# A change to a kernel

A Trainium2 kernel in Tile. Each change is traced through the code before it is run; then its result is given, and at the end why.

## The inputs

From the reference program:

~~~python
D_MODEL = 1024
BATCH = 1
SEQ = 2048
DEPTH = 2
CHUNK = 64
PLE_DIM = 256
N_A = DEPTH // 2
N_B = DEPTH - N_A
POOL_WINDOWS = (2, 4, 8, 16)
N_POOL_GROUPS = len(POOL_WINDOWS)
POOL_GROUP_DIM = D_MODEL // N_POOL_GROUPS
POOL_WMAX = max(POOL_WINDOWS)
SB_HEADS = 16
SB_HEAD_DIM = D_MODEL // SB_HEADS
SB_SCALE = SB_HEAD_DIM ** -0.5
Q_BLOCK = 128
EPS = 1e-6
kernel_name = "yoco_pool_stickbreaking_hybrid"
_drawn_inputs = setup_inputs
def setup_inputs(seed: int = 0) -> dict:
    key = jax.random.key(seed)
    ks = jax.random.split(key, 20)
    D, C = D_MODEL, POOL_GROUP_DIM
    f32 = jnp.float32
    def nrm(k, shape, fan_in, gain=1.0):
        return jax.random.normal(k, shape, f32) * (gain * fan_in ** -0.5)
    def gain(k, shape):
        return 1.0 + 0.05 * jax.random.normal(k, shape, f32)
    return {
        "x": jax.random.normal(ks[0], (BATCH, SEQ, D), f32),
        "p": jax.random.normal(ks[1], (DEPTH, BATCH, SEQ, PLE_DIM), f32),
        "a_norm": gain(ks[2], (N_A, D)),
        "a_w_in": nrm(ks[3], (N_A, D, 2 * D), D),
        "a_w_group": nrm(ks[4], (N_A, N_POOL_GROUPS, C, C), C),
        "a_scale": gain(ks[5], (N_A, D)),
        "a_w_out": nrm(ks[6], (N_A, D, D), D, 0.5),
        "kv_norm": gain(ks[7], (D,)),
        "w_kv": nrm(ks[8], (D, 2 * D), D),
        "k_norm": gain(ks[9], (SB_HEAD_DIM,)),
        "b_norm": gain(ks[10], (N_B, D)),
        "b_w_in": nrm(ks[11], (N_B, D, 2 * D), D),
        "b_q_norm": gain(ks[12], (N_B, SB_HEAD_DIM)),
        "b_w_out": nrm(ks[13], (N_B, D, D), D, 0.5),
        "ple_w": nrm(ks[14], (DEPTH, PLE_DIM, D), PLE_DIM, 0.5),
        "ple_gate_w": nrm(ks[15], (DEPTH, D, D), D),
    }
def setup_inputs(seed=0):
    import zlib
    import numpy as np
    out = dict(_drawn_inputs(seed))
    spreads = {}
    factors = {'a_norm': 3.169,
     'a_scale': 4.426,
     'kv_norm': 6.002,
     'k_norm': 8.0,
     'b_norm': 5.954,
     'b_q_norm': 8.0}
    for name, (base, spread) in spreads.items():
        noise = np.random.default_rng([zlib.crc32(name.encode()), seed]).standard_normal(out[name].shape)
        drawn = base * np.exp(spread * noise) if base else spread * noise
        out[name] = __import__('jax').numpy.asarray(drawn.astype(out[name].dtype))
    for name, factor in factors.items():
        out[name] = (out[name] * factor).astype(out[name].dtype)
    return out
~~~

## The kernel

This version passes the check below. Parts that the changes do not touch are left out, as marked.

~~~python
from contextlib import ExitStack
import concourse.bass as bass
import concourse.tile as tile
from concourse import mybir
from concourse._compat import with_exitstack
from concourse.masks import make_identity
F32 = mybir.dt.float32
F32R = mybir.dt.float32r
AF = mybir.ActivationFunctionType
ALU = mybir.AluOpType
AX = mybir.AxisListType
P = 128
D = 1024
S = 2048
KT = D // P
NH = 16
HD = 64
PLE = 256
W5 = 512
NSUB = S // W5
EPS = 1e-6
WIN = (2, 4, 8, 16)
HALO = 16
def f(ap):
    return ap.bitcast(F32)
@with_exitstack
def trunk_kernel(ctx, tc, x, p, a_norm, a_w_in, a_w_group, a_scale, a_w_out, kv_norm, w_kv,
                 k_norm, b_norm, b_w_in, b_q_norm, b_w_out, ple_w, ple_gate_w, out):
    nc = tc.nc
    V, A, G, T = nc.vector, nc.scalar, nc.gpsimd, nc.tensor
    cp = ctx.enter_context(tc.tile_pool(name="cp", bufs=1))
    dram = ctx.enter_context(tc.tile_pool(name="dram", bufs=1, space=bass.MemoryType.DRAM))
    ident = cp.tile([P, P], F32, name="ident")
    make_identity(nc, ident)
    ones = cp.tile([P, 1], F32, name="ones")
    V.memset(ones, 1.0)
    neghalf = cp.tile([P, 8], F32, name="neghalf")
    V.memset(neghalf, -0.5)
    rcnt = cp.tile([P, 4, HALO], F32, name="rcnt")
# ... lines 40 to 43 left out
    g_a = cp.tile([P, KT], F32, name="g_a")
    gains = cp.tile([P, 3 * KT], F32, name="gains")
    g_s, g_b, g_kv = (gains[:, i * KT : (i + 1) * KT] for i in range(3))
    gqk = cp.tile([P, 1], F32, name="gqk")
    qscale = cp.tile([P, NSUB * 4, NH], F32, name="qscale")
    r2all = cp.tile([P, NSUB, 4], F32, name="r2all")
    r2s = [r2all[:, s, :] for s in range(NSUB)]
    x2d = [[dram.tile([P, W5], F32, name=f"x2d{s}_{o}") for o in range(KT)] for s in range(NSUB)]
    x2p = [[dram.tile([P, 2, W5], F32, name=f"x2p{s}_{o}") for o in range(KT)] for s in range(NSUB)]
    zd = [[dram.tile([P, W5], F32, name=f"zd{s}_{o}") for o in range(KT)] for s in range(NSUB)]
    qd = [[dram.tile([P, 2, W5], F32, name=f"qd{s}_{m}") for m in range(NH // 2)] for s in range(NSUB)]
    kd = [[dram.tile([P, 2, W5], F32, name=f"kd{s}_{m}") for m in range(NH // 2)] for s in range(NSUB)]
    vd = [[dram.tile([8, P, 4, P], F32, name=f"vd{s}_{b}") for b in range(2)] for s in range(NSUB)]
    ve = [[dram.tile([4, W5], F32, name=f"ve{s}_{b}") for b in range(2)] for s in range(NSUB)]
    wod = [dram.tile([P, 2, 2, 4, P], F32, name=f"wod{o}") for o in range(KT)]
    wgd = [dram.tile([P, 2, 2, 4, P], F32, name=f"wgd{o}") for o in range(KT)]
    wzd = [dram.tile([P, 2, 2, 4, P], F32, name=f"wzd{o}") for o in range(KT)]
    wld = [dram.tile([P, 2, 2, P], F32, name=f"wld{o}") for o in range(KT)]
    wtd = {(kind, t, k): dram.tile([P, W5], F32, name=f"wt_{kind}{t}_{k}")
           for kind in "qkv" for t in (1, 2, 3, 4) for k in range(4)}
    def rsqrt_mean(out_ap, ss, n, pool, tag):
        w = ss.shape[-1]
        ms = pool.tile([P, w], F32, tag=tag + "ms", name="ms")
        G.tensor_scalar(out=ms, in0=ss, scalar1=1.0 / n, scalar2=EPS, op0=ALU.mult, op1=ALU.add)
        G.tensor_tensor(out=out_ap, in0=ms, in1=neghalf[:, 0:w], op=ALU.pow)
    state = {"w": 0, "first": True, "u": 0, "d": 0}
    split_once = {}
    def load_w(pools, src, kts, c0, n, gain=None, kept=None, stay=lambda ins: ins):
# ... lines 72 to 75 left out
        for k0 in range(0, kts, kk):
            state["u"] += 1
            pr = wpairs[state["u"] % 2].tile([P, 2, kk, n], F32R, tag="wpair", name="wpair")
# ... lines 79 to 82 left out
            raw = io.tile([P, kk, n], F32, tag="io", name="wraw")
# ... lines 84 to 94 left out
            if kept is not None:
                d = split_once[kept, c0, k0] = dram.tile([P, 2, kk, n], F32, name=f"{kept}_{c0}_{k0}")
                nc.sync.dma_start(out=d, in_=f(pr))
        return units
    def load_block(pools, src, base, gain, kind, block):
        wpairs = pools
        units = []
        for k in range(4):
            state["u"] += 1
            pr = wpairs[state["u"] % 2].tile([P, 2, 1, W5], F32R, tag="wpair", name="wpair")
            units.append(pr)
            raw = io.tile([P, W5], F32, tag="io", name="wraw")
            if block in (1, 2, 3, 4):
                nc.sync.dma_start(out=raw, in_=wtd[kind, block, k])
                A.copy(out=pr[:, 0, 0], in_=raw)
                state["w"] += 1
                (G if state["w"] % 2 else V).tensor_tensor(out=pr[:, 1, 0], in0=raw, in1=f(pr[:, 0, 0]),
                                                           op=ALU.subtract)
            else:
                row, half = {"11": (0, 0), "21": (4, 0), "22": (4, 1)}[block]
                col = base + (half ^ (kind == "v")) * W5
                nc.sync.dma_start(out=raw, in_=src[(row + k) * P : (row + k + 1) * P, col : col + W5])
                g = gain[:, row + k : row + k + 1]
                A.activation(out=pr[:, 0, 0], in_=raw, func=AF.Identity, scale=g)
                V.scalar_tensor_tensor(out=pr[:, 1, 0], in0=raw, scalar=g, in1=f(pr[:, 0, 0]),
                                       op0=ALU.mult, op1=ALU.subtract)
        return units
    def wst(units, kt, hl, c0, n=P):
        kk = units[0].shape[2]
        return units[kt // kk][:, hl, kt % kk, c0 : c0 + n]
    def product(pss_, units, acts, c0s, order=None, beside=(), begin=True, end=True):
        beside = iter(beside)
        order = order or range(len(acts))
        for kt in order:
            for ps, c0 in zip(pss_, c0s):
                T.matmul(ps, wst(units, kt, 0, c0), acts[kt][:, 0], start=(begin and kt == order[0]), stop=False)
                T.matmul(ps, wst(units, kt, 0, c0), acts[kt][:, 1], start=False, stop=False)
                T.matmul(ps, wst(units, kt, 1, c0), acts[kt][:, 0], start=False,
                         stop=(end and kt == order[-1]))
            next(beside, None)
        for _ in beside:
            pass
    io = ctx.enter_context(tc.tile_pool(name="io", bufs=10))
    act = ctx.enter_context(tc.tile_pool(name="act", bufs=22))
    wboth = ctx.enter_context(tc.tile_pool(name="wboth", bufs=6))
    psboth = ctx.enter_context(tc.tile_pool(name="psboth", bufs=2, space=bass.MemoryType.PSUM))
    def pair(nm):
        return act.tile([P, 2, W5], F32R, tag="act", name=nm)
    def load_q(c, h):
        qa = io.tile([P, W5], F32R, tag="io", name="qa")
        qb = io.tile([P, W5], F32R, tag="io", name="qb")
        rows = qd[c][h // 2][h % 2 * HD : (h % 2 + 1) * HD]
        for l in range(2):
            nc.sync.dma_start(out=f(qa)[l * HD : (l + 1) * HD], in_=rows[:, l])
            nc.sync.dma_start(out=f(qb)[(1 - l) * HD : (2 - l) * HD], in_=rows[:, l])
        return qa, qb
    def load_k(kc, h):
        kk = io.tile([P, W5], F32R, tag="io", name="kk")
        rows = kd[kc][h // 2][h % 2 * HD : (h % 2 + 1) * HD]
        for l in range(2):
            nc.sync.dma_start(out=f(kk)[l * HD : (l + 1) * HD], in_=rows[:, l])
        return kk
    def load_v(kc, h):
        vv = io.tile([P, 4, P], F32R, tag="io", name="vv")
        nc.sync.dma_start(out=f(vv), in_=vd[kc][h // 8][h % 8])
        return vv
    def stored(src):
        units = []
        for u in [src[:, 0], src[:, 1]] if len(src.shape) == 5 else [src]:
            pr = wboth.tile([P, 2, u.shape[2], P], F32R, tag="wpair", name="wpair")
            nc.sync.dma_start(out=f(pr), in_=u)
            units.append(pr)
        return units
    early = {"v": [], "s": []}
    with ExitStack() as st:
        wpair = st.enter_context(tc.tile_pool(name="wpair", bufs=6))
        wp = (wpair, wboth)
        t2 = st.enter_context(tc.tile_pool(name="t2", bufs=2))
        psd = st.enter_context(tc.tile_pool(name="psd", bufs=4, space=bass.MemoryType.PSUM))
        pst = st.enter_context(tc.tile_pool(name="pst", bufs=2, space=bass.MemoryType.PSUM))
        def dense():
            state["d"] += 1
            return (psd if state["d"] % 3 else psboth).tile([P, W5], F32, tag="psd", name="psd")
        def turned():
            return pst.tile([P, 4, P], F32, tag="pst", name="pst")
        def tmp(nm):
            return t2.tile([P, W5], F32, tag="tmp", name=nm, bufs=8)
        hp = st.enter_context(tc.tile_pool(name="hp", bufs=1))
        halo = [[hp.tile([P, HALO], F32, name=f"halo{o}_{i}") for i in range(2)] for o in range(KT)]
        for o in range(KT):
            V.memset(halo[o][0], 0.0)
        def bcast(r, nm, rb=None):
            ps = turned()
            for j in range(4):
                ins = T.transpose(ps[:, j, :], r[:, j : j + 1].to_broadcast([P, P]), ident)
                if j == 0:
                    tc.keep_in_program_order(ins)
            if rb is None:
                rb = t2.tile([P, W5], F32, tag="rb", name="rb" + nm, bufs=1)
            A.copy(out=rb, in_=ps.rearrange("q j t -> q (j t)"))
            return rb
        def split(pr, src, lo):
            A.copy(out=pr[:, 0], in_=src)
            lo.tensor_tensor(out=pr[:, 1], in0=src, in1=f(pr[:, 0]), op=ALU.subtract)
        late = []
        def settle():
            while late:
                late.pop(0)()
        chunk = [{"zs": {}, "m": {}, "fold": {}} for _ in range(NSUB)]
        def load_x(s, q):
            xs = chunk[s].setdefault("xs", [])
            xs.append([])
            for jp in range(2):
                xin = io.tile([P, 2, 2 * P], F32, tag="io", name="xin")
                t0 = s * W5 + jp * 2 * P
                ins = nc.sync.dma_start(
                    out=xin, in_=x[0, t0 : t0 + 2 * P, q * 2 * P : (q + 1) * 2 * P].rearrange("(j q) n -> q j n", q=P))
                if s:
                    tc.keep_in_program_order(ins)
                xs[q].append(xin)
        def prep(s):
            stay = (lambda ins: ins) if s else tc.keep_in_program_order
            xs, col = chunk[s]["xs"], chunk[s].setdefault("x", [])
            parts = t2.tile([P, 4, 4], F32, tag="parts", name="parts")
            def squares(q):
                for j in range(4):
                    stay(A.activation(out=tmp("junk")[:, 0 : 2 * P], in_=xs[q][j // 2][:, j % 2, :], func=AF.Square,
                                      accum_out=parts[:, q, j : j + 1]))
            def norm():
                r = t2.tile([P, 4], F32, tag="rx", name="rx")
                s2 = t2.tile([P, 2, 4], F32, tag="s2x", name="s2x")
                ss = t2.tile([P, 4], F32, tag="ssx", name="ssx")
                V.tensor_tensor(out=s2, in0=parts[:, 0:2], in1=parts[:, 2:4], op=ALU.add)
                V.tensor_tensor(out=ss, in0=s2[:, 0], in1=s2[:, 1], op=ALU.add)
                rsqrt_mean(r, ss, D, t2, "x")
                chunk[s]["r"] = r
# ... lines 231 to 252 left out
        def load_first(g):
            srcr = a_w_in[0].rearrange("(k q) n -> q k n", q=P)
            wz0["c0"] = D + g * 256
            for q in range(4):
                load_x(0, q)
                raw = (t2.tile([P, 2, 256], F32, tag="t4", name="wraw", bufs=3) if q < 3
                       else io.tile([P, 2, 256], F32, tag="io", name="wraw"))
                (nc.sync if q else nc.scalar).dma_start(out=raw, in_=srcr[:, 2 * q : 2 * q + 2, wz0["c0"] : wz0["c0"] + 256])
                wz0["raw"].append(raw)
        def first_weights(q):
            raw = wz0["raw"][q]
            state["u"] += 1
            pr = wp[state["u"] % 2].tile([P, 2, 2, 256], F32R, tag="wpair", name="wpair")
# ... lines 266 to 272 left out
            def store():
                d = split_once["wi", wz0["c0"], 2 * q] = dram.tile([P, 2, 2, 256], F32, name=f"wz0_{q}")
                nc.sync.dma_start(out=d, in_=f(pr))
# ... lines 276 to 281 left out
            def behind():
                for kt in range(KT):
                    next(lead, None)
                    if kt == 4:
                        wg.extend(load_w(wp, a_w_group[0, 3], 2, 0, 256, stay=tc.keep_in_program_order))
                    if kt > 2:
                        next(folded, None)
                    yield
                yield from folded
# ... lines 291 to 299 left out
                def load(raw=raw, p0=p0):
                    nc.sync.dma_start(
                        out=raw.rearrange("q e (k n) -> q (e k) n", k=2),
                        in_=a_w_in[0].rearrange("(k q) n -> q k n", q=P)[:, p0 : p0 + 4, g * 256 : (g + 1) * 256])
                load()
            return raws, wg
        def fold(g, raws, wg):
            units = chunk[0].setdefault("wu", {})[g] = []
            wts = []
            def across(i):
                pt = turned()
                for ct in range(2):
                    for e in range(2):
                        T.transpose(pt[:, 2 * ct + e, :], raws[i][:, e, ct * P : (ct + 1) * P], ident)
                wt = pair("wt")
                split(wt, pt.rearrange("q j t -> q (j t)"), V)
                wts.append(wt)
            def mapped(i):
# ... lines 318 to 327 left out
                pr = wp[state["u"] % 2].tile([P, 2, 2, 256], F32R, tag="wpair", name="wpair")
# ... lines 329 to 334 left out
                d = split_once["wi", g * 256, 2 * i] = dram.tile([P, 2, 2, 256], F32, name=f"wu_{g}_{i}")
# ... lines 336 to 364 left out
        def run_u(s, g, wu):
# ... lines 366 to 368 left out
            for k in range(2):
                o = 2 * g + k
                ub = t2.tile([P, HALO + W5], F32, tag="ub", name="ub", bufs=2)
# ... lines 372 to 375 left out
                while sh < win:
                    nx = t2.tile([P, HALO + W5], F32, tag="us", name="us", bufs=2)
# ... lines 378 to 384 left out
                if s == 0:
                    t0 = t2.tile([P, HALO], F32, tag="t0", name="t0")
# ... lines 387 to 393 left out
                else:
                    split(pr, po, V)
        def whole(prs, nm, place=None):
            ts = []
            for pr in prs:
                ts.append((place or tmp)(nm))
                G.tensor_tensor(out=ts[-1], in0=f(pr[:, 0]), in1=f(pr[:, 1]), op=ALU.add)
            return ts
# ... lines 402 to 416 left out
        def residual(s, ts, pss2):
            ck = chunk[s]
            for t, ps in zip(ts, pss2):
                V.tensor_tensor(out=t, in0=ps, in1=t, op=ALU.add)
            for t in ts:
                pr = pair("x1")
                split(pr, t, V)
                ck.setdefault("x1", []).append(pr)
        def fetch_p(s):
            chunk[s]["pin"] = pin = [io.tile([P, 2, PLE], F32, tag="io", name="pin") for _ in range(2)]
            for e in range(2):
                t0 = s * W5 + e * 2 * P
                nc.sync.dma_start(out=pin[e], in_=p[0, 0, t0 : t0 + 2 * P, :].rearrange("(j q) n -> q j n", q=P))
        def load_p(s):
            pin, col = chunk[s].pop("pin"), []
            for k in range(2):
                pt = turned()
                for j in range(4):
                    T.transpose(pt[:, j, :], pin[j // 2][:, j % 2, k * P : (k + 1) * P], ident)
                pr = pair("ple")
                split(pr, pt.rearrange("q j t -> q (j t)"), V)
                col.append(pr)
            chunk[s]["p"] = col
        def run_g(s, b, wg, wl):
# ... lines 441 to 445 left out
            def turning():
                for kt in range(KT):
                    if kt in (3, 6) and s % 2 == 0:
                        next(chunk[s]["nxt"], None)
                    yield
# ... lines 451 to 464 left out
            for k in range(2):
# ... lines 466 to 468 left out
                if o:
                    na = t2.tile([P, W5], F32, tag="acc", name="acc")
# ... lines 471 to 473 left out
        def norm2(s):
            ck = chunk[s]
            if "r2" not in ck:
                ps = turned()
                for j in range(4):
                    T.matmul(ps[:, 0, j : j + 1], ck["acc"][:, j * P : (j + 1) * P], ones, start=True, stop=True)
                ss = t2.tile([P, 4], F32, tag="ssx", name="ss2")
                A.copy(out=ss, in_=ps[:, 0, 0:4])
                rsqrt_mean(r2s[s], ss, D, t2, "x")
                ck["r2"] = r2s[s]
        def rj(s, j):
            return chunk[s]["r2"][:, j : j + 1]
        def out_tile(kind, s, b, j):
            if kind == "v" and s == NSUB - 1 and b:
                both = f(pair("vl"))
                chunk[s].setdefault("vl", {})[j] = both[:, 1]
                return both[:, 0]
            return t2.tile([P, W5], F32, tag="tmp", name="vr" if kind == "v" else "qs", bufs=8)
        couple = [{"banks": {}, "sums": {}, "next": {}} for _ in range(NSUB // 2)]
        clock, todo, lag = [0], [], []
        def later(k, fn):
            todo.append((clock[0] + k, fn))
        def tick():
            clock[0] += 1
            for item in [t for t in todo if t[0] <= clock[0]]:
                todo.remove(item)
                item[1]()
            if lag and lag[0][0] <= clock[0]:
                lag.pop(0)[1]()
        def load_left(e, name, ks):
            cp_ = couple[e // 2]
            for k in ks:
                pr = pair(name)
                src = x2p[e + 1][4 + k] if name == "a22" else x2p[e][k + (4 if name == "a12" else 0)]
                nc.sync.dma_start(out=f(pr), in_=src)
                cp_.setdefault(name, []).append(pr)
        def fetch(s, o):
            t = io.tile([P, W5], F32, tag="io", name="xsum")
            nc.sync.dma_start(out=t, in_=x2d[s][o])
            return t
        def put(e, name, t, lo):
            pr = pair(name)
            split(pr, t, lo)
            couple[e // 2].setdefault(name, []).append(pr)
        def sum12(e, k):
            a21, a22, a11 = fetch(e + 1, k), fetch(e + 1, 4 + k), fetch(e, k)
            G.tensor_tensor(out=a22, in0=a21, in1=a22, op=ALU.add)
            put(e, "s1", a22, V)
            V.tensor_tensor(out=a11, in0=a22, in1=a11, op=ALU.subtract)
            put(e, "s2", a11, G)
        def sum4(e, k):
            s2, a12 = couple[e // 2]["s2"][k], fetch(e, 4 + k)
            G.tensor_tensor(out=a12, in0=a12, in1=f(s2[:, 0]), op=ALU.subtract)
            V.tensor_tensor(out=a12, in0=a12, in1=f(s2[:, 1]), op=ALU.subtract)
            put(e, "s4", a12, G)
        def sum3(e, k):
            a11, a21 = fetch(e, k), fetch(e + 1, k)
            G.tensor_tensor(out=a11, in0=a11, in1=a21, op=ALU.subtract)
            put(e, "s3", a11, V)
        def run_block(e, kind, block, ws):
# ... lines 534 to 537 left out
            for i in range(4):
# ... lines 539 to 550 left out
                first, second = int(kind == "v"), int(kind != "v")
                if block == "11":
                    A.copy(out=sums[i], in_=ps)
                elif block == 2:
                    V.tensor_tensor(out=sums[i], in0=ps, in1=sums[i], op=ALU.add)
                elif block == 1:
                    V.tensor_tensor(out=nexts[i], in0=ps, in1=sums[i], op=ALU.add)
                elif block == "21":
                    final(kind, e, first, i, ps, None)
                elif block == "22":
                    final(kind, e, second, i, ps, sums[i])
                elif block == 3:
                    final(kind, e + 1, second, i, ps, nexts[i])
                else:
                    final(kind, e + 1, first, i, ps, sums[i])
                if kind != "q" and block in (3, 4) and i % 2 and "nxt" in chunk[e + 1]:
                    next(chunk[e + 1]["nxt"], None)
                tick()
        def final(kind, s, b, j, ps, more):
            t = out_tile(kind, s, b, j)
            r2 = r2s[s][:, j : j + 1]
            if kind == "v":
                if more is None:
                    A.activation(out=t, in_=ps, func=AF.Identity, scale=r2)
                else:
                    V.tensor_tensor(out=t, in0=ps, in1=more, op=ALU.add)
                    A.activation(out=t, in_=t, func=AF.Identity, scale=r2)
                later(1, lambda: values(s, b, j, t))
                return
            if more is None:
                A.copy(out=t, in_=ps)
            else:
                V.tensor_tensor(out=t, in0=ps, in1=more, op=ALU.add)
            keyed(s, kind, b, j, t, r2)
        def values(s, b, j, vr):
            last = s == NSUB - 1 and b
            queue = nc.sync if last else nc.scalar
            vrs, parts = chunk[s].setdefault(("vr", b), {}), chunk[s].setdefault(("vs", b), {})
            vr8 = vr.rearrange("q (h d) -> q h d", d=HD)
            if last:
                vs = chunk[s]["vl"][j]
            else:
                nth[0] += 1
                vs = t2.tile([P, W5], F32, tag=("qn", "ub", "us")[nth[0] % 3], name="vs", bufs=2)
            vrs[j], parts[j] = vr, vs
            queue.dma_start(out=ve[s][b][j : j + 1], in_=vr[P - 1 : P])
            def rows(stay=lambda ins: ins):
                for lo, hi in ((0, 112), (112, P - 1)):
                    stay(queue.dma_start(out=vs[lo + 1 : hi + 1], in_=vr[lo:hi]))
            def first(j, stay=lambda ins: ins):
                vs = parts[j]
                if j:
                    stay(queue.dma_start(out=vs[0:1], in_=vrs[j - 1][P - 1 : P]))
                elif s:
                    stay(queue.dma_start(out=vs[0:1], in_=ve[s - 1][b][3:4]))
                else:
                    V.memset(vs[0:1], 0.0)
            if last:
                early["s"].append((j, lambda: (rows(tc.keep_in_program_order), first(j, tc.keep_in_program_order))))
                early["v"].append((j, lambda: differences(s, b, j, vr8, vs.rearrange("q (h d) -> q h d", d=HD))))
                return
            rows()
            for i in (j, j + 1):
                if i in parts and (not i or i - 1 in vrs):
                    first(i)
                    both = [a[i].rearrange("q (h d) -> q h d", d=HD) for a in (vrs, parts)]
                    late.append(lambda i=i, both=both: differences(s, b, i, *both))
            while len(late) > 2:
                late.pop(0)()
        def differences(s, b, j, vr, vs):
            if s == NSUB - 1 and b:
                stay = tc.keep_in_program_order
                vv = pair("vv").rearrange("q e (g n) -> q (e g) n", n=2 * HD).rearrange("q h (e d) -> q h e d", d=HD)
            else:
                stay = lambda ins: ins
                vv = t2.tile([P, 8, 2, HD], F32R, tag="t4", name="vv", bufs=3)
            stay(G.tensor_tensor(out=vs, in0=vs, in1=vr, op=ALU.subtract))
            stay(A.copy(out=vv[:, :, 0, :], in_=vs))
            stay(V.tensor_tensor(out=vv[:, :, 1, :], in0=vs, in1=f(vv[:, :, 0, :]), op=ALU.subtract))
            stay(nc.sync.dma_start(
                out=vd[s][b][:, :, j, :].rearrange("h q n -> q h n"), in_=f(vv).rearrange("q h e d -> q h (e d)")))
        def keyed(s, kind, b, j, qs, scale):
            qs = qs.rearrange("q (h d) -> q h d", d=HD)
            sq = t2.tile([P, 8, HD], F32, tag="tmp", name="sqq", bufs=8)
            A.activation(out=sq, in_=qs, func=AF.Square, scale=scale)
            ss = t2.tile([P, 8], F32, tag="ssq", name="ssq", bufs=4)
            V.tensor_reduce(out=ss, in_=sq, op=ALU.add, axis=AX.X)
            rq = t2.tile([P, 8], F32, tag="rq", name="rq", bufs=6)
            rsqrt_mean(rq, ss, HD, t2, "q")
            if kind == "q":
                G.tensor_scalar(out=qscale[:, 4 * s + j, 8 * b : 8 * b + 8], in0=rq, scalar1=scale, scalar2=-1.0,
                                op0=ALU.mult, op1=ALU.mult)
                turn_heads(s, kind, b, j, qs)
                return
            G.tensor_scalar(out=rq, in0=rq, scalar1=scale, scalar2=None, op0=ALU.mult)
            later(4, lambda: normed(s, kind, b, j, qs, rq))
        nth = [0]
        def normed(s, kind, b, j, qs, rq):
            nth[0] += 1
            qn = t2.tile([P, 8, HD], F32, tag=("qn", "ub", "us")[nth[0] % 3], name="qn", bufs=2)
            wide = rq.unsqueeze(2).to_broadcast([P, 8, HD])
            tc.keep_in_program_order(V.tensor_tensor(out=qn, in0=qs, in1=wide, op=ALU.mult))
            turn_heads(s, kind, b, j, qn)
        def turn_heads(s, kind, b, j, rows_j):
            rows = chunk[s].setdefault((kind, b), {})
            rows[j] = rows_j
            if j % 2 == 0:
                return
            def finish(m):
                pt = turned()
                for i in range(4):
                    ins = T.transpose(
                        pt[:, i, :],
                        rows[j - 1 + i % 2][:, 2 * (m + i // 2) : 2 * (m + i // 2) + 2, :].rearrange("q h d -> q (h d)"),
                        ident)
                    if i == 0:
                        tc.keep_in_program_order(ins)
                pt = pt.rearrange("q j t -> q (j t)")
                hl = t2.tile([P, 2, W5], F32R, tag="t4", name="hl", bufs=3)
                if kind == "k":
                    split(hl, pt, V)
                else:
                    A.activation(out=hl[:, 0], in_=pt, func=AF.Identity, scale=gqk)
                    V.scalar_tensor_tensor(out=hl[:, 1], in0=pt, scalar=gqk, in1=f(hl[:, 0]),
                                           op0=ALU.mult, op1=ALU.subtract)
                dst = kd if kind == "k" else qd
                for e in range(2):
                    nc.sync.dma_start(out=dst[s][4 * b + m + e][:, :, (j - 1) * P : (j + 1) * P],
                                      in_=f(hl)[:, :, e * 2 * P : (e + 1) * 2 * P])
            for m in (0, 2):
                lag.append((clock[0] + 2, lambda m=m: finish(m)))
        def turn_rows(dst, rows):
            n = rows.shape[0]
            pt = turned()
            T.transpose(pt[:, 0, :n], rows, ident[:n, :n])
            return A.copy(out=dst, in_=pt[:, 0, :n])
        def load_gains(vs, dst):
            rows = t2.tile([len(vs) * KT, P], F32, tag="grow", name="grow", bufs=1)
            for i, v in enumerate(vs):
                (nc.scalar if state["first"] else nc.sync).dma_start(
                    out=rows[i * KT : (i + 1) * KT], in_=v.rearrange("(k q) -> k q", q=P))
            return turn_rows(dst, rows)
        def load_head_gains():
            rows = t2.tile([2, P], F32, tag="hrow", name="hrow", bufs=1)
            for i, v in enumerate((k_norm, b_q_norm[0])):
                for e in range(2):
                    nc.sync.dma_start(out=rows[i : i + 1, e * HD : (e + 1) * HD], in_=v.rearrange("(o d) -> o d", o=1))
            gs = t2.tile([P, 2], F32, tag="gs", name="gs", bufs=1)
            turn_rows(gs, rows)
            V.scalar_tensor_tensor(out=gqk, in0=gs[:, 1:2], scalar=HD ** -0.5, in1=gs[:, 0:1],
                                   op0=ALU.mult, op1=ALU.mult)
        steps = []
        for s in range(NSUB):
            for g in (3, 2, 1, 0):
                def load(g=g, s=s, z=0):
                    if not s and z and g < 3:
                        chunk[0]["fold"][g] = load_fold(g)
                    if not s and not z:
                        return (None,)
                    return (load_w(wp, a_w_in[0], KT, z * D + g * 256, 256, g_a, "wi"),)
# ... lines 711 to 721 left out
            for blocks in (("11", "21"), (2,), (1, "22"), (3, 4)):
                for kind, wsrc, base, gain in (("q", b_w_in[0], 0, g_b), ("k", w_kv, 0, g_kv), ("v", w_kv, D, g_kv)):
                    for block in blocks:
                        def load(wsrc=wsrc, base=base, gain=gain, kind=kind, block=block):
                            return (load_block(wp, wsrc, base, gain, kind, block),)
                        steps.append((load, lambda *w, e=s - 1, kind=kind, block=block: run_block(e, kind, block, *w)))
        def combine(kind, src, base, gain, k):
            half = []
            for row in (k, 4 + k):
                raw = f(t2.tile([P, 2, W5], F32R, tag="t4", name="craw", bufs=3))
                nc.sync.dma_start(out=raw.rearrange("q e n -> q (e n)"), in_=src[row * P : (row + 1) * P, base : base + D])
                g = gain[:, row : row + 1]
                A.activation(out=raw, in_=raw, func=AF.Identity, scale=g)
                half.append(raw)
            (b11, b12), (b21, b22) = ((h[:, kind == "v"], h[:, kind != "v"]) for h in half)
            t3, t2_ = tmp("ct3"), tmp("ct2")
            G.tensor_tensor(out=t3, in0=b22, in1=b12, op=ALU.subtract)
            G.tensor_tensor(out=b12, in0=b12, in1=b11, op=ALU.subtract)
# ... lines 740 to 743 left out
        def keep(src, kts, k0, o, dst, gain=None):
            raw = io.tile([P, kts, P], F32, tag="io", name="kraw")
            nc.sync.dma_start(out=raw, in_=src.rearrange("(k q) n -> q k n", q=P)[:, k0 : k0 + kts, o * P : (o + 1) * P])
            pr = t2.tile([P, 2, kts, P], F32R, tag="t4", name="kpair", bufs=3)
            if gain is None:
                split(pr, raw, G)
            else:
                for j in range(kts):
                    g = gain[:, k0 + j : k0 + j + 1]
                    A.activation(out=pr[:, 0, j], in_=raw[:, j], func=AF.Identity, scale=g)
                    V.scalar_tensor_tensor(out=pr[:, 1, j], in0=raw[:, j], scalar=g, in1=f(pr[:, 0, j]),
                                           op0=ALU.mult, op1=ALU.subtract)
            nc.sync.dma_start(out=dst, in_=f(pr))
        kept = []
        for o in range(KT):
            for i in range(2):
                kept.append(lambda o=o, i=i: keep(b_w_in[0], 4, 4 * i, 8 + o, wzd[o][:, i], g_b))
                kept.append(lambda o=o, i=i: keep(b_w_out[0], 4, 4 * i, o, wod[o][:, i]))
                kept.append(lambda o=o, i=i: keep(ple_gate_w[1], 4, 4 * i, o, wgd[o][:, i]))
            kept.append(lambda o=o: keep(ple_w[1], 2, 0, o, wld[o]))
        combos = [lambda kind=kind, src=src, base=base, gain=gain, k=k: combine(kind, src, base, gain, k)
                  for kind, src, base, gain in (("q", b_w_in[0], 0, g_b), ("k", w_kv, 0, g_kv), ("v", w_kv, D, g_kv))
                  for k in range(4)]
        aside = {}
        for i, combo in enumerate(combos):
            aside[i // 4 and 1, 8 + (i % 4 if i < 4 else i - 4)] = [combo]
        places = [(1, 16 + i) for i in range(1, 21)] + [(s, i) for s in (2, 3) for i in (8, 9, 9, 10, 10, 11, 11, 12, 13, 14)]
        places += [(3, 16 + i) for i in range(1, 17)]
        for place, fn in zip(places, kept):
            aside.setdefault(place, []).append(fn)
        assert len(places) == len(kept)
        turned_gain = load_gains([a_norm[0]], g_a)
        load_first(3)
        chunk[0]["fold"][3] = load_fold(3)
        tc.keep_in_program_order(turned_gain)
        state["first"] = False
        ready = [(None,)]
        place = [(s, n) for s in range(NSUB) for n in range(37 if s % 2 else 16)]
        for i, (_, run) in enumerate(steps):
            s, step = place[i]
            n = step - 16
            if step == 10:
                fetch_p(s)
# ... lines 787 to 802 left out
            if s == NSUB - 1 and n in (18, 19, 20):
                for o in (2 * n - 36, 2 * n - 35):
                    pr = pair("xz")
                    nc.sync.dma_start(out=f(pr), in_=x2p[s][o])
                    chunk[s].setdefault("xz", []).append(pr)
            if s % 2:
                quarter = n - 15
            else:
                quarter = step - 11
            if s + 1 < NSUB and 0 <= quarter < 4:
                load_x(s + 1, quarter)
                if "nxt" not in chunk[s]:
                    chunk[s]["nxt"] = prep(s + 1)
            ahead_of = 3 if step >= 14 and s % 2 else 2
            while len(ready) < ahead_of and i + len(ready) < len(steps):
                ready.append(steps[i + len(ready)][0]())
            if i + 1 == len(steps):
                early["q"] = load_q(NSUB - 1, 0)
                lag.append((clock[0], lambda: early.update(k=[load_k(NSUB - 1, 0), load_k(NSUB - 2, 0)])))
                early["w"] = stored(wzd[0])
            run(*ready.pop(0))
            if not i:
                load_gains([a_scale[0], b_norm[0], kv_norm], gains)
                load_head_gains()
            if n == 1 or s % 2 and not step:
                norm2(s - (not step))
            for fn in aside.pop((s, step), []):
                fn()
        assert not aside
        while todo or lag:
            tick()
        early["v"] = [fn for _, fn in sorted(early["v"], key=lambda a: a[0])]
        early["s"] = [fn for _, fn in sorted(early["s"], key=lambda a: a[0])]
        settle()
    with ExitStack() as st:
        kap = st.enter_context(tc.tile_pool(name="kap", bufs=1))
        ppool = st.enter_context(tc.tile_pool(name="ppool", bufs=12))
        t2 = st.enter_context(tc.tile_pool(name="s2", bufs=2))
        psa = st.enter_context(tc.tile_pool(name="psa", bufs=2, space=bass.MemoryType.PSUM))
        pso = st.enter_context(tc.tile_pool(name="pso", bufs=2, space=bass.MemoryType.PSUM))
        psl = st.enter_context(tc.tile_pool(name="psl", bufs=2, space=bass.MemoryType.PSUM))
        NK = 4
        kaps = [kap.tile([P, W5], F32, name=f"kap{i}") for i in range(NK)]
        zeros = kap.tile([P, 1], F32, name="zeros")
        V.memset(zeros, 0.0)
        ahead = kap.tile([P, W5], F32, name="ahead")
# ... lines 849 to 853 left out
        def soon(k, fn):
            if tail[0]:
                fn()
                return lambda: None
            item = (now[0] + k, len(due), fn)
            due.append(item)
            def force():
                if item in due:
                    due.remove(item)
                    fn()
            return force
        def settle(n=None):
            while due and (n is None or min(due, key=lambda d: d[0])[0] <= n):
                item = min(due, key=lambda d: d[0])
                due.remove(item)
                item[2]()
        def stay(ins):
            return ins if tail[0] else tc.keep_in_program_order(ins)
        def load_ends(c):
            raw = t2.tile([8, W5], F32, tag="tmp", name="ends", bufs=4)
            for b in range(2):
                nc.sync.dma_start(out=raw[4 * b : 4 * b + 4], in_=ve[c][b])
            def turned():
                pt = psa.tile([P, 4, 8], F32, tag="psa", name="psae")
                for m in range(4):
                    T.transpose(pt[:, m, :], raw[:, m * P : (m + 1) * P], ident[0:8, 0:8])
                en = t2.tile([P, NH // 2, 4], F32, tag="en", name="en")
                A.copy(out=en.rearrange("q (b m) j -> q m b j", b=2), in_=pt.rearrange("q m (b j) -> q m b j", b=2))
                ends[c] = en
            return turned
        def front(st, j):
            w = (j + 1) * P if st["diag"] else W5
            r0 = W5 - w
            ps = psl.tile([P, W5], F32, tag="psl", name="psl")
# ... lines 888 to 894 left out
            def scan():
                pp = ppool.tile([P, W5], F32, tag="pp", name="pp")
                if st["diag"]:
                    V.tensor_tensor_scan(out=pp[:, r0:][:, ::-1], data0=kp[:, r0:][:, ::-1],
                                         data1=ahead[:, r0:][:, ::-1], initial=1.0, op0=ALU.mult, op1=ALU.max)
                else:
                    V.tensor_tensor_scan(out=pp[:, ::-1], data0=kp[:, ::-1], data1=zeros.to_broadcast([P, W5]),
                                         initial=st["carry"][j], op0=ALU.mult, op1=ALU.add)
                st["carry"][j] = pp[:, r0 : r0 + 1]
                st["a"].append((pp, r0))
            return scan
        def turn(st, kt):
            j0 = kt if st["diag"] else 0
            pt = psa.tile([P, W5], F32, tag="psa", name="psa")
            for j in range(j0, 4):
                pp, r0 = st["a"][j]
                T.transpose(pt[:, j * P : (j + 1) * P], pp[:, r0 + kt * P : r0 + (kt + 1) * P], ident)
            at = pair("at")
            cs = slice(j0 * P, W5)
            A.copy(out=at[:, 0, cs], in_=pt[:, cs])
            V.tensor_tensor(out=at[:, 1, cs], in0=pt[:, cs], in1=f(at[:, 0, cs]), op=ALU.subtract)
            st["at"][kt] = at
        def gather(st, kt):
            cs = slice((kt if st["diag"] else 0) * P, W5)
            if st["diag"] and kt == 0:
                st["o"].append(pso.tile([P, W5], F32, tag="pso", name="pso"))
# ... lines 921 to 923 left out
            if st["last"] and kt == 3:
                half, os, c, h2 = st["h"] % 2, st["os"], st["c"], st["h"] // 2
                mine, other = slice(half * HD, (half + 1) * HD), slice((1 - half) * HD, (2 - half) * HD)
                def gated():
                    zt = t2.tile([P, W5], F32, tag="zt", name="zt", bufs=1)
                    nc.sync.dma_start(out=zt, in_=zd[c][h2])
                    for j in range(4):
                        js = slice(j * P, (j + 1) * P)
                        stay(A.activation(out=os[:, js], in_=os[:, js], func=AF.Identity,
                                          bias=ends[c][:, h2, j : j + 1]))
                    G.tensor_tensor(out=os, in0=os, in1=zt, op=ALU.mult)
# ... lines 935 to 939 left out
        def dense():
            if tail[0] and tail[0] % 4:
                tail[0] += 1
                return psl.tile([P, W5], F32, tag="psl", name="psdt")
            if tail[0]:
                tail[0] += 1
            return psboth.tile([P, W5], F32, tag="psd", name="psd")
        def piecewise(ps, units, acts, c0):
            n = len(acts)
            for kt in range(n):
                T.matmul(ps, wst(units, kt, 0, c0), acts[kt][:, 0], start=(kt == 0), stop=False)
                yield
                T.matmul(ps, wst(units, kt, 0, c0), acts[kt][:, 1], start=False, stop=False)
                yield
                T.matmul(ps, wst(units, kt, 1, c0), acts[kt][:, 0], start=False, stop=(kt == n - 1))
                yield
        def pair_up(c):
            if len(ogs[c]) < len(outs[c]):
                os = outs[c][len(ogs[c])]
                pr = pair("og")
                stay(A.copy(out=pr[:, 0], in_=os))
                soon(1, lambda: V.tensor_tensor(out=pr[:, 1], in0=os, in1=f(pr[:, 0]), op=ALU.subtract))
                ogs[c].append(pr)
        def gate_z(c):
# ... lines 964 to 968 left out
            ps = (psl if "w" in early else psa).tile([P, 4, P], F32, tag="psl" if "w" in early else "psa", name="psar")
            for j in range(4):
                T.transpose(ps[:, j, :], r2s[c][:, j : j + 1].to_broadcast([P, P]), ident)
            rb = kap.tile([P, W5], F32, tag="rb", name="rb")
            A.copy(out=rb, in_=ps.rearrange("q j t -> q (j t)"))
            for o in range(KT):
# ... lines 975 to 977 left out
                zr = t2.tile([P, W5], F32, tag="tmp", name="zr", bufs=4)
                V.tensor_tensor(out=zr, in0=ps, in1=rb, op=ALU.mult)
                def silu(o=o, zr=zr):
                    sg = t2.tile([P, W5], F32, tag="tmp", name="sgz", bufs=4)
                    stay(A.activation(out=sg, in_=zr, func=AF.Sigmoid))
                    G.tensor_tensor(out=zr, in0=zr, in1=sg, op=ALU.mult)
                    nc.sync.dma_start(out=zd[c][o], in_=zr)
# ... lines 985 to 987 left out
        POSTZ = 8 * 24
        POST = 8 * 24 + 8 * 31 + 2
        def post(c):
            pin = t2.tile([P, 4, PLE], F32, tag="pin", name="pin", bufs=1)
# ... lines 992 to 996 left out
            for o in range(KT):
                wo = stored(wod[o])
                xr = t2.tile([P, W5], F32, tag="tmp", name="xr", bufs=4)
# ... lines 1000 to 1004 left out
                def halves(pr=pr, xr=xr):
                    stay(A.copy(out=pr[:, 0], in_=xr))
                    G.tensor_tensor(out=pr[:, 1], in0=xr, in1=f(pr[:, 0]), op=ALU.subtract)
# ... lines 1008 to 1010 left out
            for k in range(2):
                pt = psa.tile([P, W5], F32, tag="psa", name="psap")
# ... lines 1013 to 1021 left out
            for o in range(KT):
# ... lines 1023 to 1026 left out
                sg = t2.tile([P, W5], F32, tag="tmp", name="sg", bufs=4)
# ... lines 1028 to 1034 left out
                def finish(o=o, sg=sg, summed=summed):
                    summed()
                    pt = psa.tile([P, 4, P], F32, tag="psa", name="psao")
                    for j in range(4):
                        T.transpose(pt[:, j, :], sg[:, j * P : (j + 1) * P], ident)
                    ot = t2.tile([P, 4, P], F32, tag="ot", name="ot", bufs=1)
                    A.copy(out=ot, in_=pt)
                    nc.sync.dma_start(
                        out=out[0, c * W5 : (c + 1) * W5, o * P : (o + 1) * P].rearrange("(t q) n -> q t n", q=P),
                        in_=ot)
# ... lines 1045 to 1052 left out
        def beside(c):
            if c < NSUB - 1:
                yield from post(c + 1)
                return
            for cz in range(c, -1, -1):
                yield from gate_z(cz)
        outs = {c: [] for c in range(NSUB)}
        ogs = {c: [] for c in range(NSUB)}
        slots = []
# ... lines 1062 to 1066 left out
        LAG_T, LAG_G = 6, 8
        AHEAD = 4
# ... lines 1069 to 1071 left out
        def begin(i):
            c, h, kc = slots[i]
            if kc == c:
                if h == 1:
                    early["ends"] = load_ends(c)
                os = head["os"] if h % 2 else t2.tile([P, W5], F32, tag="os", name="os", bufs=9)
                head.clear()
                head.update(q=early.pop("q", None) or load_q(c, h), carry=[None] * 4, o=[], os=os)
            kk = early["k"].pop(0) if early["k"] else load_k(kc, h)
            active[i] = dict(head, c=c, h=h, k=kk, v=load_v(kc, h), diag=kc == c, last=kc == 0, a=[], at={})
# ... lines 1082 to 1123 left out
        for _ in filler:
            settle()
        tail[0] = 1
        for _ in post(0):
            pass
_INS = ['x', 'p', 'a_norm', 'a_w_in', 'a_w_group', 'a_scale', 'a_w_out', 'kv_norm', 'w_kv', 'k_norm',
        'b_norm', 'b_w_in', 'b_q_norm', 'b_w_out', 'ple_w', 'ple_gate_w']
_OUTS = [((1, 2048, 1024), 'float32')]
def kernel(**inputs):
# ... lines 1133 to 1139 left out
    for name in _INS:
        a = _np.ascontiguousarray(inputs[name])
        arrays[f"in_{name}_dram"] = a
        args.append(nc.dram_tensor(f"in_{name}_dram", a.shape, _mybir.dt.from_np(a.dtype), kind="ExternalInput").ap())
    for i, (shape, dtype) in enumerate(_OUTS):
        dt = _mybir.dt.from_np(_np.dtype(dtype))
        args.append(nc.dram_tensor(f"out_{i}_dram", shape, dt, kind="ExternalOutput").ap())
# ... lines 1147 to 1152 left out
~~~

## The check

Each version is built for the chip and then run in the instruction-level simulator with its race detector on. The run must end, and the outputs must be finite and agree with the reference within bounds. A version can fail by a data race, a semaphore race, a deadlock, NaN or inf, wrong values, a read of memory that it has not written, or a refusal by the build. The simulator fills memory that was never written with NaN and refuses most reads of bytes that still belong to an earlier tile. Tile gives a tile its slot at its first write; tiles of one tag take their slots in the order in which the code first writes them, while other ready work may be reordered; a deadlock over slots is found when the kernel is built. The race detector takes semaphore waits and drains, with what follows from them, as order. Queue order serves between TensorE's matmuls and transposes, except in the row-tile case below; on another engine it does not order a compute instruction's write after an earlier compute instruction's read, whatever the distance. It also counts as data races, when nothing orders them, two engines on one PSUM bank and 32-partition quadrant, reads included; two matmuls from different row tiles of one tiling mode into one bank and quadrant; and two Pool instructions in which different Q7 cores both read or both write the same 16 partitions, the cores being counted from each operand's start partition. A wait on an engine's compute instruction covers its earlier compute instructions. Most reads of SBUF or PSUM bytes last written under another tensor's name are refused, padding included.

## Change 1, to the kernel above

~~~diff
--- before.py
+++ after.py
@@ -178,7 +178,7 @@
         def turned():
             return pst.tile([P, 4, P], F32, tag="pst", name="pst")
         def tmp(nm):
-            return t2.tile([P, W5], F32, tag="tmp", name=nm, bufs=8)
+            return t2.tile([P, W5], F32, tag="tmp", name=nm, bufs=10)
         hp = st.enter_context(tc.tile_pool(name="hp", bufs=1))
         halo = [[hp.tile([P, HALO], F32, name=f"halo{o}_{i}") for i in range(2)] for o in range(KT)]
         for o in range(KT):
@@ -488,7 +488,8 @@
                 both = f(pair("vl"))
                 chunk[s].setdefault("vl", {})[j] = both[:, 1]
                 return both[:, 0]
-            return t2.tile([P, W5], F32, tag="tmp", name="vr" if kind == "v" else "qs", bufs=8)
+            return tmp("vr" if kind == "v" else "qs")
+        nth = [0]
         couple = [{"banks": {}, "sums": {}, "next": {}} for _ in range(NSUB // 2)]
         clock, todo, lag = [0], [], []
         def later(k, fn):
@@ -563,7 +564,7 @@
                     final(kind, e + 1, second, i, ps, nexts[i])
                 else:
                     final(kind, e + 1, first, i, ps, sums[i])
-                if kind != "q" and block in (3, 4) and i % 2 and "nxt" in chunk[e + 1]:
+                if kind != "k" and block in (3, 4) and i % 2 and "nxt" in chunk[e + 1]:
                     next(chunk[e + 1]["nxt"], None)
                 tick()
         def final(kind, s, b, j, ps, more):
@@ -591,7 +592,8 @@
                 vs = chunk[s]["vl"][j]
             else:
                 nth[0] += 1
-                vs = t2.tile([P, W5], F32, tag=("qn", "ub", "us")[nth[0] % 3], name="vs", bufs=2)
+                tag = "tmp" if nth[0] % 3 else "us"
+                vs = t2.tile([P, W5], F32, tag=tag, name="vs", bufs=10 if tag == "tmp" else 2)
             vrs[j], parts[j] = vr, vs
             queue.dma_start(out=ve[s][b][j : j + 1], in_=vr[P - 1 : P])
             def rows(stay=lambda ins: ins):
@@ -614,9 +616,7 @@
                 if i in parts and (not i or i - 1 in vrs):
                     first(i)
                     both = [a[i].rearrange("q (h d) -> q h d", d=HD) for a in (vrs, parts)]
-                    late.append(lambda i=i, both=both: differences(s, b, i, *both))
-            while len(late) > 2:
-                late.pop(0)()
+                    later(4, lambda i=i, both=both: differences(s, b, i, *both))
         def differences(s, b, j, vr, vs):
             if s == NSUB - 1 and b:
                 stay = tc.keep_in_program_order
@@ -631,11 +631,11 @@
                 out=vd[s][b][:, :, j, :].rearrange("h q n -> q h n"), in_=f(vv).rearrange("q h e d -> q h (e d)")))
         def keyed(s, kind, b, j, qs, scale):
             qs = qs.rearrange("q (h d) -> q h d", d=HD)
-            sq = t2.tile([P, 8, HD], F32, tag="tmp", name="sqq", bufs=8)
+            sq = t2.tile([P, 8, HD], F32, tag="ub", name="sqq", bufs=2)
             A.activation(out=sq, in_=qs, func=AF.Square, scale=scale)
-            ss = t2.tile([P, 8], F32, tag="ssq", name="ssq", bufs=4)
+            ss = t2.tile([P, 8], F32, tag="ssq", name="ssq", bufs=8)
             V.tensor_reduce(out=ss, in_=sq, op=ALU.add, axis=AX.X)
-            rq = t2.tile([P, 8], F32, tag="rq", name="rq", bufs=6)
+            rq = t2.tile([P, 8], F32, tag="rq", name="rq", bufs=10)
             rsqrt_mean(rq, ss, HD, t2, "q")
             if kind == "q":
                 G.tensor_scalar(out=qscale[:, 4 * s + j, 8 * b : 8 * b + 8], in0=rq, scalar1=scale, scalar2=-1.0,
@@ -643,14 +643,11 @@
                 turn_heads(s, kind, b, j, qs)
                 return
             G.tensor_scalar(out=rq, in0=rq, scalar1=scale, scalar2=None, op0=ALU.mult)
-            later(4, lambda: normed(s, kind, b, j, qs, rq))
-        nth = [0]
-        def normed(s, kind, b, j, qs, rq):
-            nth[0] += 1
-            qn = t2.tile([P, 8, HD], F32, tag=("qn", "ub", "us")[nth[0] % 3], name="qn", bufs=2)
-            wide = rq.unsqueeze(2).to_broadcast([P, 8, HD])
-            tc.keep_in_program_order(V.tensor_tensor(out=qn, in0=qs, in1=wide, op=ALU.mult))
-            turn_heads(s, kind, b, j, qn)
+            def normed():
+                wide = rq.unsqueeze(2).to_broadcast([P, 8, HD])
+                tc.keep_in_program_order(V.tensor_tensor(out=qs, in0=qs, in1=wide, op=ALU.mult))
+                turn_heads(s, kind, b, j, qs)
+            later(6, normed)
         def turn_heads(s, kind, b, j, rows_j):
             rows = chunk[s].setdefault((kind, b), {})
             rows[j] = rows_j
@@ -677,6 +674,11 @@
                 for e in range(2):
                     nc.sync.dma_start(out=dst[s][4 * b + m + e][:, :, (j - 1) * P : (j + 1) * P],
                                       in_=f(hl)[:, :, e * 2 * P : (e + 1) * 2 * P])
+                if s == NSUB - 1 and not b and j == 3 and not m:
+                    if kind == "q":
+                        early["q"] = load_q(s, 0)
+                    else:
+                        early["k"] = [load_k(s, 0), load_k(s - 1, 0)]
             for m in (0, 2):
                 lag.append((clock[0] + 2, lambda m=m: finish(m)))
         def turn_rows(dst, rows):
@@ -720,7 +722,7 @@
             if s % 2 == 0:
                 continue
             for blocks in (("11", "21"), (2,), (1, "22"), (3, 4)):
-                for kind, wsrc, base, gain in (("q", b_w_in[0], 0, g_b), ("k", w_kv, 0, g_kv), ("v", w_kv, D, g_kv)):
+                for kind, wsrc, base, gain in (("k", w_kv, 0, g_kv), ("q", b_w_in[0], 0, g_b), ("v", w_kv, D, g_kv)):
                     for block in blocks:
                         def load(wsrc=wsrc, base=base, gain=gain, kind=kind, block=block):
                             return (load_block(wp, wsrc, base, gain, kind, block),)
@@ -766,7 +768,7 @@
                   for k in range(4)]
         aside = {}
         for i, combo in enumerate(combos):
-            aside[i // 4 and 1, 8 + (i % 4 if i < 4 else i - 4)] = [combo]
+            aside[i // 6, (8, 9, 10, 12, 13, 14)[i % 6]] = [combo]
         places = [(1, 16 + i) for i in range(1, 21)] + [(s, i) for s in (2, 3) for i in (8, 9, 9, 10, 10, 11, 11, 12, 13, 14)]
         places += [(3, 16 + i) for i in range(1, 17)]
         for place, fn in zip(places, kept):
@@ -817,14 +819,12 @@
             while len(ready) < ahead_of and i + len(ready) < len(steps):
                 ready.append(steps[i + len(ready)][0]())
             if i + 1 == len(steps):
-                early["q"] = load_q(NSUB - 1, 0)
-                lag.append((clock[0], lambda: early.update(k=[load_k(NSUB - 1, 0), load_k(NSUB - 2, 0)])))
                 early["w"] = stored(wzd[0])
             run(*ready.pop(0))
             if not i:
                 load_gains([a_scale[0], b_norm[0], kv_norm], gains)
                 load_head_gains()
-            if n == 1 or s % 2 and not step:
+            if n == 8 or s % 2 and not step:
                 norm2(s - (not step))
             for fn in aside.pop((s, step), []):
                 fn()
~~~

### Trace

1. The hunks in order:
 - `tmp` goes from 8 to 10 slots.
 - `out_tile` calls `tmp`, and `nth` moves up.
 - The `nxt` advance skips "k" instead of "q".
 - `values` takes `vs` from "tmp" twice in three, otherwise from "us".
 - `late` becomes `later(4, ...)`.
 - `sqq` moves to "ub", `ssq` to 8 slots, `rq` to 10.
 - `normed` works in place on `qs`, 6 ticks on, and tag "qn" disappears.
 - Early q and k loads move into `finish`.
 - Block kinds run k, q, v.
 - Combos get new places.
 - `norm2` of an odd chunk moves from n == 1 to n == 8.

2. Space. Does SBUF still fit? Bytes per partition:
 - io 10×2048 = 20480, act 22×4096 = 90112, wboth 24576, wpair 24576: 159744.
 - tmp 20480, t4 12288, ub and us 8448, rb 2048, acc 4096: 207104.
 - cp about 2080 and hp 1024: 210208.
 - Small t2 tiles, including ssq 256 and rq 320, about 2208: 212416.

 The Trainium skill's SBUF page gives about 208 KiB usable, 212992. The change adds 4096 for tmp and 256 for the small tags, and removes 4096 with "qn": net +256. The printed tiles fit with a few hundred bytes spare. Some tiles may stand in left-out lines; that remainder cannot be formed.

3. Tags. `sqq` needs 2048 bytes in the 2112-byte "ub" slot, with 2 bufs as in `run_u`. It is written whole by the Square and read by `tensor_reduce`. All printed phase-one users of "tmp" now say 10. `nth` is defined before `values` is called. Closed.

4. In-place `normed`. `qs` is read by the Square, then multiplied by `rq` into itself, then transposed. Tile tracks the write after the Square's read across engines. Input and output are exactly the same elements, so there is no partial overlap. The last reader of `rq` is 6 ticks on, so about seven are live against 10 slots.

5. Do "tmp" slots deadlock in k3,k4,q3,q4 of e=0? Number the iterations from k3.
 - k tile n is normed at clock n+6. Pair 0 finishes at clocks 9 and 10, pair 1 at 11 and 12.
 - `lag` pops one per tick, so then q0 at 13 and 14, k2 at 15 and 16, q1 at 17 and 18, k3 at 19 and 20, q2 at 21 and 22, q3 at 23 and 24.
 - Iteration 9: tiles 0..9 are 10 live. At iteration 11 tiles 2..11 are 10 live, and the `junk` behind them waits for the clock-12 finish, whose transposes need only tiles 2 and 3, already normed.
 - Iteration 13: 14 − 4 = 10. Iteration 15: 16 − 6 = 10, with `junk` again eleventh, freed by the clock-16 finish.

 None of these releases needs the blocked tile.

6. The v3 and v4 continuation. `nth` reaches 8 after v21 and v22, so v3 uses us, tmp, tmp, us.
 - Iteration 16: 8 old plus vr0 = 9. Iteration 17: vr1 = 10.
 - Clock 18: vs1 is eleventh and waits for the q1 finish of that same tick, which frees two.
 - Iteration 18: vr2 = 10. Clock 19: vs2 waits for the k3 finish at clock 20, and vr3 stands behind it. That finish follows matmuls on T whose banks exist: one final is held up against six dense banks.
 - vr4 waits for `differences` 0 at clock 21, which reads vr0, vs0 and a "t4" slot ordered before the q2 finish. vs4 and vr5 take what `differences` 1 frees, and vs5 what the q2 finish frees.

 Each wait points at work that can go ahead. The kept-in-order V multiplies end at clock 13, before this stretch.

7. "us" lives 4 ticks and is taken every third tick, so at most 2 are live. "t4" is written in code order and freed by its own DMA.

8. Can the `nxt` items close a cycle? They now run at n = 17..20 instead of 15, 16, 19, 20, so each quarter's `load_x` precedes them at least as early. If x transposes needed `norm`, pst order could tie them to a blocked `junk`. `norm` is a separate function feeding `r`; the rest of `prep` is left out. No printed line makes such a cycle.

9. v differences. `later(4)` runs after `rows()` and `first(i)` are issued. vrs[j-1] is read by `first(j)` one tick after its own `values`, before its own difference at tick 4, so its slot is still held. `while todo or lag: tick()` drains the remainder. The last b=1 chunk still goes through `early`.

10. Early loads. For s=3, b=0 comes from block 4. The hook fires at j=3, m=0, after the write of columns 256..511 of `qd[3][0]` or `kd[3][0]`. Columns 0..255 came from the j=1 finish, earlier in the FIFO. `kd[2][0]` was written at blocks 21 and 22. All rows have a writer before the read, and Tile orders the DRAM tiles. Both keys exist by clock 23, before `begin(0)`. Four io slots stay held, and the raws of the weight loads free after their split.

11. Block order. The k and q sums are per kind in the visible finals, and `final` gets the same (s, b, j). The setup in `run_block` is left out; whether it keys on the first kind cannot be seen.

12. Combos. Keys are (0, 8,9,10,12,13,14) and the same for chunk 1: twelve distinct keys, all reached, none overlapping `places` in chunk 1 (17..36). So `assert not aside` holds. Gains are loaded after step i=0, before step 8. The last combo is at chunk 1 step 14. The first reader is block 2 at n=6, whose load is issued at most two steps ahead. `wtd` is written first.

13. `norm2`. At n=8 of an odd chunk `not step` is 0, so it writes r2s[s]. The first printed reader is block 3 at n=15. Even chunks get theirs at step 0 of the next, before block 21. The acc tile stays live longer, with no newer accumulation until the next chunk.

14. Weighing. The riskiest new use is the "tmp" ring under k, q and v together. It oversubscribes in trace order, but each release shown in steps 5 and 6 is independent of the blocked write. Second is the narrow space margin, moved by only 256 bytes. No certain fault was found; a deadlock through left-out lines remains the main residual. The forecast is a pass.

Verdict before the run: it passes the check (chance of passing: 77 in 100).

### Result

The version deadlocked.

~~~text
DeadlockException: Deadlock detected!
Tile ub_7498 (needed by I-7499, InstTensorCopy from kernel.py::372) is waiting for a slot of tag 'ub' (without tag= or offset=, a tile's tag is its name) of pool 't2' (bufs=2); all of that tag's slots are held by ub_7336, ub_7352.
Tile us_7342 (needed by I-7343, InstTensorTensor from kernel.py::379) is waiting for a slot of tag 'us' (without tag= or offset=, a tile's tag is its name) of pool 't2' (bufs=2); all of that tag's slots are held by us_7340, vs_7131.
Tile psd_7606 (needed by I-7608, InstMatmult from kernel.py::130) is waiting for a slot of tag 'psd' (without tag= or offset=, a tile's tag is its name) of pool 'psd' (bufs=4); all of that tag's slots are held by psd_7376, psd_7448, psd_7449, psd_7535.
Tile psd_7607 (needed by I-7611, InstMatmult from kernel.py::130) is waiting for a slot of tag 'psd' (without tag= or offset=, a tile's tag is its name) of pool 'psboth' (bufs=2); all of that tag's slots are held by psd_7377, psd_7534.
Tile wpair_7752 (needed by I-7755, InstTensorCopy from kernel.py::86) is waiting for a slot of tag 'wpair' (without tag= or offset=, a tile's tag is its name) of pool 'wboth' (bufs=6); all of that tag's slots are held by wpair_7526, wpair_7530, wpair_7598, wpair_7602, wpair_7680, wpair_7684.
Tile wpair_7757 (needed by I-7760, InstTensorCopy from kernel.py::86) is waiting for a slot of tag 'wpair' (without tag= or offset=, a tile's tag is its name) of pool 'wpair' (bufs=6); all of that tag's slots are held by wpair_7528, wpair_7532, wpair_7600, wpair_7604, wpair_7682, wpair_7686.
Tile wraw_7925 (needed by I-7926, InstDMACopy from kernel.py::84) is waiting for a slot of tag 'io' of pool 'io' (bufs=10); all of that tag's slots are held by wraw_7753, wraw_7758, wraw_7763, wraw_7768, wraw_7847, wraw_7852, wraw_7857, wraw_7862, wraw_7915, wraw_7920.
If the tiles on a line above must be live at the same time, raise bufs= for their tag or give some of them another tag.
[cut]
~~~

## Trying a fix

The line for `us` (bufs=2) names us_7340, a shifted sum of `run_u`, and vs_7131 as holders, while us_7342 wants the next. The change put `differences` behind `later(4, ...)`, but only `tick()` runs `todo`, and printed code ticks only in `run_block` and after all steps. In the first pair v3 and v4 end at clock 24; the differences of the last four tiles are due at 25 to 28. Their `nth` is 13 to 16, so number 15 holds a `us` slot until chunk 3 ticks, behind chunk 2's `run_u`. The other printed lines (`ub`, `psd`, `wpair`, `wraw`) likely follow from that stop; the message is cut. A repair must issue those differences before chunk 2. Draining after step 36 also frees their seven `tmp` tiles, which more `us` slots would not.

~~~diff
--- before.py
+++ after.py
@@ -829,4 +829,7 @@
             for fn in aside.pop((s, step), []):
                 fn()
+            if step == 36:
+                while todo or lag:
+                    tick()
         assert not aside
         while todo or lag:
~~~

Step 36 exists only in odd chunks, so the delayed differences of chunk 1 are now written before chunk 2's `run_u`, and both `us` slots come free. Their inputs are already issued, and each `vv` is freed by its own DMA. No space is added. In chunk 3 the drain merely precedes the old one. Remaining risks are a fault hidden so far in the second pair: four `io` slots held by early loads, or left-out lines that use them. Chance of passing: 77 in 100.

The patched version passed the check.

The pass confirms that issuing the pending differences at the couple's end cures the fault; which printed waits followed from it, called likely, stays unproven, and the patched version was not run on a chip. The drain gives up the tick delay of those differences. "before chunk 2" is too strict: they are needed before later dense work blocks them, so a few ticks early in chunk 2 would likely serve too.

## Why change 1 failed

The rule is the one stated under "The check": tiles of one tag are first written in code order. It explains why the late differences could not simply run ahead. Each first writes `vv`, a "t4" tile, and in code that tile comes after the twenty `kpair` tiles that `keep` makes in chunks 2 and 3 before chunk 3's first block. Those need `kraw` from the "io" ring, which backs up behind the stalled dense steps. This closing link is likely; the message does not name it. Before the change, `while len(late) > 2` issued all but two differences without waiting for a tick.

On a chip. The build stops while the instructions are being ordered, so no program exists and nothing reaches a chip.

The trace in hindsight. Step 7 went wrong: "'us' lives 4 ticks and is taken every third tick, so at most 2 are live." It treated ticks as continuous, and counted only `vs` tiles although `run_u` takes both "us" slots. Step 9 added that `while todo or lag: tick()` "drains the remainder", without asking what is coded between the last block of the first couple and the next tick. Setting the due clocks against the `tick()` in `run_block` would have shown four differences crossing the dense steps. Steps 5 and 6 stopped before that boundary, and step 14 weighed only "each release shown in steps 5 and 6", so it never asked about the releases beyond it.

Two smaller slips did not decide the result. Step 8 says the `nxt` items ran at n = 15, 16, 19, 20 before. With q first and "q" skipped they already ran at n = 17..20. Step 10 says `kd[2][0]` was written at blocks 21 and 22, but for "k" block 22 writes b=1, so of those two only block 21 writes it.

`settle()` could drain the old `late` list, but it cannot drain `todo`. The only printed call to this `settle()` is the closing one; whether left-out lines call it between couples cannot be seen.

To carry over. When deferred work moves from a list to a tick-counted queue, find every place that ticks and trace what is still pending at the last tick before a long stretch without any. Check which shared-tag slots that work holds and which slots its own instructions need behind later code.
